# A change to a kernel

A Trainium2 kernel in raw Bass. Each change is traced through the code before it is run; then its result is given, and at the end why.

## The inputs

From the reference program:

~~~python
D_MODEL = 1024
BATCH = 1
SEQ = 256
DEPTH = 1
HEAD_DIM = 64
N_Q_HEADS = D_MODEL // HEAD_DIM
N_KV_HEADS = N_Q_HEADS // 4
Q_PER_KV = N_Q_HEADS // N_KV_HEADS
ATTN_WIDTH = N_Q_HEADS * HEAD_DIM
KV_WIDTH = N_KV_HEADS * HEAD_DIM
WINDOW = 128
ATTN_BLOCK = 128
ROPE_THETA = 10000.0
CONV_WIDTH = D_MODEL
CONV_KERNEL = 3
N_BRANCH = 2
IN_WIDTH = ATTN_WIDTH + 2 * KV_WIDTH + 3 * CONV_WIDTH + N_BRANCH * D_MODEL
N_EXPERTS = 32
TOP_K = 4
D_FF = D_MODEL
SWIGLU_LIMIT = 7.0
SWIGLU_ALPHA = 1.702
MOE_BLOCK = 128
RMS_EPS = 1e-5
kernel_name = "hybrid_swa_shortconv_moe_block"
_drawn_inputs = setup_inputs
def setup_inputs(seed: int = 0) -> dict:
    key = jax.random.key(seed)
    ks = jax.random.split(key, 20)
    f32 = jnp.float32
    nrm = lambda k, shape, s: jax.random.normal(k, shape, f32) * s
    L = DEPTH
    return {
        "x": nrm(ks[0], (BATCH, SEQ, D_MODEL), 1.0),
        "g_mix": 1.0 + nrm(ks[1], (L, D_MODEL), 0.02),
        "w_in": nrm(ks[2], (L, D_MODEL, IN_WIDTH), D_MODEL ** -0.5),
        "b_in": nrm(ks[3], (L, IN_WIDTH), 0.02),
        "sinks": nrm(ks[4], (L, N_Q_HEADS), 0.5),
        "w_conv": nrm(ks[5], (L, CONV_KERNEL, CONV_WIDTH), CONV_KERNEL ** -0.5),
        "w_attn_o": nrm(ks[6], (L, ATTN_WIDTH, D_MODEL), ATTN_WIDTH ** -0.5),
        "w_conv_o": nrm(ks[7], (L, CONV_WIDTH, D_MODEL), CONV_WIDTH ** -0.5),
        "w_out": nrm(ks[8], (L, D_MODEL, D_MODEL), D_MODEL ** -0.5),
        "g_ffn": 1.0 + nrm(ks[9], (L, D_MODEL), 0.02),
        "w_router": nrm(ks[10], (L, D_MODEL, N_EXPERTS), D_MODEL ** -0.5),
        "b_router": nrm(ks[11], (L, N_EXPERTS), 0.01),
        "w_gate": nrm(ks[12], (L, N_EXPERTS, D_MODEL, D_FF), D_MODEL ** -0.5),
        "b_gate": nrm(ks[13], (L, N_EXPERTS, D_FF), 0.02),
        "w_up": nrm(ks[14], (L, N_EXPERTS, D_MODEL, D_FF), D_MODEL ** -0.5),
        "b_up": nrm(ks[15], (L, N_EXPERTS, D_FF), 0.02),
        "w_down": nrm(ks[16], (L, N_EXPERTS, D_FF, D_MODEL), D_FF ** -0.5),
        "b_down": nrm(ks[17], (L, N_EXPERTS, D_MODEL), 0.02),
        "g_final": 1.0 + nrm(ks[18], (D_MODEL,), 0.02),
    }
def setup_inputs(seed=0):
    import zlib
    import numpy as np
    out = dict(_drawn_inputs(seed))
    spreads = {}
    factors = {'sinks': 4.911, 'b_gate': 6.776, 'b_up': 8.0, 'b_down': 6.53, 'g_final': 2.902}
    for name, (base, spread) in spreads.items():
        noise = np.random.default_rng([zlib.crc32(name.encode()), seed]).standard_normal(out[name].shape)
        drawn = base * np.exp(spread * noise) if base else spread * noise
        out[name] = __import__('jax').numpy.asarray(drawn.astype(out[name].dtype))
    for name, factor in factors.items():
        out[name] = (out[name] * factor).astype(out[name].dtype)
    return out
~~~

## The kernel

This version passes the check below. Parts that the changes do not touch are left out, as marked.

~~~python
from contextlib import ExitStack
import concourse.bass as bass
import numpy as np
from concourse import mybir
F32 = mybir.dt.float32
F32R = mybir.dt.float32r
BF16 = mybir.dt.bfloat16
I32 = mybir.dt.int32
U32 = mybir.dt.uint32
ALU = mybir.AluOpType
ACT = mybir.ActivationFunctionType
AX = mybir.AxisListType
P = 128
D = 1024
KB = D // P
T = 256
TT = T // P
HD = 64
NQ = D // HD
NKV = NQ // 4
NE = 32
TOPK = 4
EPS = 1e-5
# ... lines 24 to 30 left out
PW = 256
BQ = D // 4
NIN = 6 * NKV + 2
NP1 = NIN + 12
RING1 = 3
RUN = 4
RUNS = KB // RUN
RING = 40 // RUN
AREAS = RUN // 2
PHYS = [5, 2, 9, 3, 4, 1, 0, 6, 7, 8]
# ... lines 41 to 53 stand in the diff
C_ID, C_COL, C_FIRST = 0, 128, 136
C_TRI, C_ONE = 136, 264
C_IOTA, C_UP = 392, 456
C_SPENT = 520
C_SEL, C_M0, C_M1 = 520, 552, 680
C_COS, C_SIN = 936, 1192
C_W = C_SPENT + D
def shape_constants():
# ... lines 62 to 70 left out
    half = HD // 2
    inv = np.float32(10000.0) ** (-np.arange(half, dtype=np.float32) / np.float32(half))
    ang = np.arange(T, dtype=np.float32)[None, :] * inv[p % half][:, None]
    c[:, C_COS:C_COS + T] = np.cos(ang)
    c[:, C_SIN:C_SIN + T] = np.sin(ang) * np.where(p % HD < half, -1.0, 1.0)[:, None]
# ... lines 76 to 80 left out
class Steps:
    def __init__(self, eng, sem):
        self.eng, self.sem, self.n, self.base = eng, sem, 0, 0
# ... lines 84 to 87 left out
    def begin_loop(self, i, per_turn):
        self.at, self.per_turn, self.before = self.n, per_turn, self.base
        self.base = self.before + i * per_turn
    def end_loop(self, turns):
        assert self.n - self.at == self.per_turn, (self.n - self.at, self.per_turn)
        self.base = self.before
        self.n = self.at + self.per_turn * turns
def hybrid_block(nc, A, out):
    ctx = ExitStack()
    with ctx:
        def sb(name, shape, dt=F32):
            return ctx.enter_context(nc.sbuf_tensor(name, shape, dt))
        def sem(name):
            return ctx.enter_context(nc.semaphore(name))
        ring_at = -(-nc.sbuf_base // 32) * 32
        ring = sb("ring", [P, RING, RUN * D])
        cst = sb("cst", [P, C_W])
        xres = sb("xres", [P, TT, D])
        gbc = sb("gbc", [P, D])
        wr = sb("wr", [P, KB, NE])
        bias3 = sb("bias3", [3 * NE, 2, D], BF16)
        pick = sb("pick", [3 * NE, NE], BF16)
        chosen = sb("chosen", [3 * NE, CW], BF16)
# ... lines 111 to 118 stand in the diff
        small = sb("small", [P, 64])
        tri16 = sb("tri16", [P, 2 * P], BF16)
        pos = sb("pos", [P, TT, NE + 1])
        wgt = sb("wgt", [P, TT, NE + 1])
        Mf = sb("Mf", [P, TT, NE])
        Mb = sb("Mb", [P, TT, NE], BF16)
        cnt = sb("cnt", [P, NE])
        novt = sb("novt", [P, 1], I32)
        psum = ctx.enter_context(nc.psum_tensor("psum", [P, 8, 512], F32))
        def slot(s):
            return ring[:, s // AREAS, (s % AREAS) * KB * PW:(s % AREAS + 1) * KB * PW]
        def parts(name, at, shape):
            return nc.alloc_sbuf_tensor_at(name, shape, F32R, offset=at)
        def at_slot(s):
            return ring_at + s * KB * PW * 4
        normed_at, mt_at = at_slot(16), at_slot(17)
        normed = nc.alloc_sbuf_tensor_at("normed", [P, TT, D], F32, offset=normed_at)
        mt = nc.alloc_sbuf_tensor_at("mt", [P, KB, T], F32, offset=mt_at)
        hh = parts("hh", at_slot(4), [P, 2, KB, T])
        hH, hL = hh[:, 0], hh[:, 1]
# ... lines 139 to 141 left out
        wH, wL = w2[:, :, 0], w2[:, :, 1]
# ... lines 143 to 145 left out
        kz = slot(3).rearrange("p (g h t) -> p g h t", g=NKV, h=2)
# ... lines 147 to 163 left out
        S = work[:, 256:512]
# ... lines 165 to 176 left out
        ysb = work[:, 3584:4096]
        ysq = work[:, 1024:3072].rearrange("p (b n) -> p b n", b=2 * TT)
        guarded = sb("guarded", [P, TT, TOPK + NE])
        lg = guarded[:, :, TOPK:TOPK + NE]
        less4 = work[:, 4840:4840 + TT * (TOPK + NE)].rearrange("p (t e) -> p t e", t=TT)
        top8 = work[:, 4976:4992].rearrange("p (t k) -> p t k", t=TT)
        below = work[:, 4912:4976].rearrange("p (t e) -> p t e", t=TT)
        tops = work[:, 4992:4994]
        more = work[:, 4608:4608 + NK * NE]
        bv = ph1[:, 2688:2688 + PW]
        wT = sb("wT", [NE, T])
        Gr = work[:, 4712:4840].rearrange("p (t c) -> p t c", t=TT)
        Mr0 = work[:, 4994:4996]
        posT = work[0:NE, 4096:4096 + T]
        ovF = work[0:NE, 4360:4360 + NK]
        ovn, ovo = work[0:NE, 4372:4373], work[0:NE, 4373:4374]
        ovE, ovK, ovR = (work[0:NE, 4380 + n * NJ:4380 + (n + 1) * NJ] for n in range(3))
        posO = work[:, 4608:4608 + TT * NJ].rearrange("p (t j) -> p t j", t=TT)
        wgtO = work[:, 4608 + 2 * NJ:4608 + 4 * NJ].rearrange("p (t j) -> p t j", t=TT)
        eid = sb("eid", [1, NJ], I32)
        ident, tri, ones = cst[:, C_ID:C_ID + P], cst[:, C_TRI:C_TRI + P], cst[:, C_ONE:C_ONE + P]
        iota = cst[:, C_IOTA:C_IOTA + CW]
        count_up = cst[:, C_UP:C_UP + CW]
        g1T, bT, wcT, g2T = parT[:, 0:8], parT[:, 8:60], parT[:, 60:84], parT[:, 84:92]
        piece_full = [sem(f"piece_full{s}") for s in range(RING1)]
        slot_full = [sem(f"slot_full{s}") for s in range(RING)]
# ... lines 203 to 209 stand in the diff
        bias_in, bias_cut, bias_rest, bias_out = sem("bias_in"), sem("bias_cut"), sem("bias_rest"), sem("bias_out")
        dve_step, act_step, pool_step = sem("dve_step"), sem("act_step"), sem("pool_step")
        ssq_ready, ms_ready, rstd_ready, normed_ready = (sem("ssq_ready"), sem("ms_ready"), sem("rstd_ready"),
                                                         sem("normed_ready"))
        par_turned, par_ready, x_turned, hT_ready = sem("par_turned"), sem("par_ready"), sem("x_turned"), sem("hT_ready")
# ... lines 215 to 217 left out
        wH_ready, first_high = sem("wH_ready"), sem("first_high")
        wL0_ready, wL1_ready = sem("wL0_ready"), sem("wL1_ready")
        hH_ready, zH_ready, zL_ready, aH_ready = sem("hH_ready"), sem("zH_ready"), sem("zL_ready"), sem("aH_ready")
# ... lines 221 to 245 left out
        gfin_in, x2g_ready, out_done = sem("gfin_in"), sem("x2g_ready"), sem("out_done")
        out_ready = [[sem(f"out_ready{t}{h}") for h in range(2)] for t in range(TT)]
        def pieces(w):
            return w.rearrange("(k p) n -> p k n", p=P)
        w_in, w_ao, w_co, w_o = (pieces(A[n][0]) for n in ("w_in", "w_attn_o", "w_conv_o", "w_out"))
        experts = [A[n].rearrange("l e (p h r) n -> (l e) p h r n", p=P, r=RUN) for n in ("w_gate", "w_up")]
        experts.append(A["w_down"].rearrange("l e (h p r) n -> (l e) p h r n", p=P, r=RUN))
        KCOL, VCOL = D // PW, D // PW + 1
        first = (D + 512) // PW
        CB, CC, CX, GA, GC = (first + 4 * n for n in range(5))
        body_cols = [0, CC, CX, CB, GA, GC]
        def phys(r):
            return PHYS[r]
        def out_bank(i, t):
            n = NIN + 2 * NKV + i
            return n % 3 if t == 0 else {0: 5, NKV - 1: (n + 1) % 3}.get(i, n % 3)
        block = ctx.enter_context(nc.Block())
        @block.sync
        def _(sp):
            def load1(s, src):
# ... lines 266 to 272 stand in the diff
            sp.dma_start(bv, A["b_in"][0:1, VCOL * PW:(VCOL + 1) * PW].partition_broadcast(P)).then_inc(small_in, 16)
            sp.dma_start(snk[:, :], A["sinks"][0:1, :].partition_broadcast(P)).then_inc(small_in, 16)
            sp.dma_start(wr[:, :, :], A["w_router"][0].rearrange("(k p) e -> p k e", p=P)).then_inc(small_in, 16)
            sp.dma_start(brt[:, :], A["b_router"][0:1, :].partition_broadcast(P)).then_inc(small_in, 16)
            sp.dma_start(g2k[:, :], A["g_ffn"][0].rearrange("(p k) -> p k", k=KB)).then_inc(small_in, 16)
# ... lines 278 to 281 left out
            def load_halves(e, p, r, wait):
# ... lines 283 to 286 left out
                for h, (a, b, full) in enumerate(cuts):
                    wait(h)
                    sp.dma_start(ring[:, s, a * D:b * D], src[:, :, a:b, :].rearrange("a p r n -> p (a r n)")).then_inc(full, 16)
            def slot_split(n):
                sp.wait_ge(wL0_ready, n + (1 - RING1))
                sp.wait_ge(wL1_ready, n + (1 - RING1))
            ahead = [(0, 1), (0, 2), (0, 3), (0, 4), (0, 5), (1, 0)]
            with sp.Fori(0, NKV - 1) as i:
                for at, (later, c) in enumerate(ahead):
                    slot_split(i * 6 + (3 + at))
                    load1((3 + at) % RING1, w_in[:, :, bass.ds(i * PW + (body_cols[c] + later) * PW, PW)])
            def place_bias(part):
# ... lines 299 to 302 left out
                for quarter in range(4):
                    sp.dma_start(bias3[(2 - part) * NE:(3 - part) * NE, :, quarter * BQ:(quarter + 1) * BQ],
                                 bcut[quarter:P:4, part, :, :]).then_inc(bias_out, 16)
# ... lines 306 to 309 left out
            for nth, src in enumerate(tail):
# ... lines 311 to 318 left out
                if nth == 3:
                    sp.dma_start(gbc[:, :], A["g_final"].rearrange("(a d) -> a d", a=1).partition_broadcast(P)).then_inc(gfin_in, 16)
                if nth == 8:
                    sp.wait_ge(pT_turned, NKV)
                    for m, name in enumerate(("b_gate", "b_up")):
                        sp.dma_start(bias[:, m, :], A[name][0].rearrange("e (q c) -> (e q) c", c=BQ)).then_inc(bias_in, 16)
                    sp.wait_ge(rotated, NKV + 1)
                    sp.wait_ge(max_ready, NKV)
                    sp.dma_start(bdn, A["b_down"][0]).then_inc(bdn_in, 16)
# ... lines 328 to 344 left out
            def expert_turn(it, first):
                for c in range(UNROLL):
                    def wait(r, s):
# ... lines 348 to 356 left out
                        if not (first and p < RING):
                            sp.wait_ge(weights_used, it * (UNROLL * EP) + (p + 1 - RING))
                        else:
                            for area in range(s * AREAS, (s + 1) * AREAS):
                                if area < RING1:
                                    slot_split(max(n for n in range(NP1) if n % RING1 == area) + RING1)
                                elif area == RING1:
# ... lines 364 to 367 left out
                    load_expert(it * UNROLL + c, c, wait)
            expert_turn(0, True)
            with sp.Fori(1, NE // UNROLL) as it:
                expert_turn(it, False)
            a, b = NE - 2, NE - 1
            pair = [(e, r) for e in (a, b) for r in range(2 * RUNS)] + [(e, r) for e in (a, b) for r in range(2 * RUNS, EP)]
            for nth, (e, r) in enumerate(pair):
# ... lines 375 to 382 left out
            with sp.If(nov > 0):
                sp.wait_ge(ov_dve, 3)
                with sp.Fori(0, nov) as j:
# ... lines 386 to 398 stand in the diff
                return psum[:, b, lo:lo + n]
            def project_T(b, n, par, src, between=None):
                high, low = src
                for m in range(2):
                    if m and between is not None:
                        between()
                    pe.wait_ge(wH_ready, n * 2 + (m + 1))
                    for k in range(KB):
                        for x in (low, high):
                            pe.matmul(bank(b, m * T, T), wH[:, par, m, k, :], x[:, k, :], start=(k == 0 and x is low),
                                      stop=False)
                    pe.wait_ge((wL0_ready, wL1_ready)[m], n + 1)
                    for k in range(KB):
                        mm = pe.matmul(bank(b, m * T, T), wL[:, par, m, k, :], high[:, k, :], start=False, stop=(k == KB - 1))
                    mm.then_inc(blocks_done, 1)
            def project_both(b, n, par, both, between=None):
                for m in range(2):
                    if m and between is not None:
                        between()
                    pe.wait_ge(wH_ready, n * 2 + (m + 1))
                    for k in range(KB):
                        pe.matmul(bank(b[m]).rearrange("p (x t) -> p x t", x=2), wH[:, par, m, k, :], both[:, :, k, :],
                                  start=(k == 0), stop=(k == KB - 1))
                    pe.wait_ge((wL0_ready, wL1_ready)[m], n + 1)
                    for k in range(KB):
                        mm = pe.matmul(bank(b[m], 0, T), wL[:, par, m, k, :], both[:, 0, k, :], start=False, stop=(k == KB - 1),
                                       skip_group_check=True)
                    mm.then_inc(blocks_done, 1)
            def project(b, n, par, src, between=None, late=None, by_rows=None):
                high, low = src
                pe.wait_ge(wH_ready, n * 2 + 2)
                def block(t, ks, within=None):
                    for k, x, w in [(k, x, wH) for k in ks for x in (low, high)] + [(k, high, wL) for k in ks]:
                        if w is wL and k == ks[0]:
                            if t == 0:
                                pe.wait_ge(wL0_ready, n + 1)
                                pe.wait_ge(wL1_ready, n + 1)
                            if within is not None:
                                within()
                        mm = pe.matmul(bank(b[t], t * PW, PW).rearrange("p (m n) -> p m n", m=2),
                                       x[:, k, t * P:(t + 1) * P], w[:, par, :, k, :],
                                       start=(k == 0 and x is low), stop=(k == KB - 1 and w is wL))
# ... lines 441 to 451 left out
                    if t and between is not None:
                        between()
                    mm = block(t, range(KB) if late is None else range(KB - 2, KB))
# ... lines 455 to 462 stand in the diff
            def project_first(banks, src):
# ... lines 464 to 472 stand in the diff
                    pe.wait_ge((wL0_ready, wL1_ready)[m], 1)
                    for k in range(KB):
                        mm = pe.matmul(bank(banks[m], 0, T), wL[:, 0, m, k, :], high[:, k, :], start=False, stop=(k == KB - 1))
                    mm.then_inc(blocks_done, 1)
            pe.wait_ge(kz_ready, 1)
# ... lines 478 to 489 stand in the diff
            with pe.Fori(0, NKV) as i:
                project_both(Q_BANKS, i * 6 + 2, 0, hh)
                project_both(C_BANKS, i * 6 + 3, 1, hh, lambda: pe.wait_ge(bank6_read, i + 1))
                def scores():
                    pe.wait_ge(rotated, i + 2)
                    pe.wait_ge(kcur_ready, i + 1)
                    for m in range(2):
                        for h in range(2):
                            a = slice(64 * h, 64 * h + 64)
                            pe.matmul(bank((3, 7)[h], m * P, P), q[a, m, 0:P], kcur[a, 0:P], start=True, stop=True,
                                      tile_position=(64 * h, 0))
                    for m in range(2):
                        for h in range(2):
                            a = slice(64 * h, 64 * h + 64)
                            mm = pe.matmul(bank(4 + h, m * T, T), q[a, m, P:2 * P], kcur[a, :], start=True,
                                           stop=True, tile_position=(64 * h, 0))
                    mm.then_inc(scores_ready, 1)
                project_T(1, i * 6 + 4, 0, (hH, hL), scores)
                pe.wait_ge(raw_ready, i + 2)
                project_T(2, i * 6 + 5, 1, (hH, hL))
                pe.wait_ge(cc_ready, i + 1)
                project_T(0, i * 6 + 6, 0, (hH, hL))
                pe.wait_ge(p_ready, i + 1)
                for h in range(4):
                    pe.transpose(bank(3, h * P, P), sm[:, h * P:(h + 1) * P], ident)
                for n in range(8):
                    tr = pe.transpose(bank(4 + n // 4, (n % 4) * P, P), sm[:, 512 + n * P:512 + (n + 1) * P], ident)
                tr.then_inc(pT_turned, 1)
# ... lines 518 to 548 left out
            def turn_rows(i, t):
                for k in range(2):
                    at = i * PW + k * P
                    tr = pe.transpose(bank(3 + i % 3, k * T + t * P, P), xres[:, t, at:at + P], ident)
                return tr
            def turn_x1(i):
                pe.wait_ge(x1_ready, i + 1)
                for t in range(TT):
                    tr = turn_rows(i, t)
                tr.then_inc(x1_turned, 1)
# ... lines 559 to 601 left out
            pe.matmul(bank(7, 128, NE), one16, Mb[:, 1, :], start=False, stop=True).then_inc(ranks_ready, 1)
# ... lines 603 to 610 left out
            def turn_xe(nth):
                pe.wait_ge(rows_ready, nth + 1)
                for r in range(RUN):
                    tr = pe.transpose(bank(6, r * P, P), rows.rearrange("p (i r) -> p i r", r=RUN)[:, :, r], ident)
                tr.then_inc(xe_turned, 1)
            def turn_first():
                for half, came in enumerate((rows_half, rows_ready)):
                    pe.wait_ge(came, 1)
                    for r in range(2 * half, 2 * half + 2):
                        tr = pe.transpose(bank(5 + half, r * P, P), rows.rearrange("p (i r) -> p i r", r=RUN)[:, :, r], ident)
                    tr.then_inc((first_turned, xe_turned)[half], 1)
# ... lines 622 to 662 left out
            def turn_weights(j):
                pe.wait_ge(Gw_ready, j + 1)
                for t in range(TT):
                    tr = pe.transpose(bank(4, t * P, P), Gw[:, t, :, :].rearrange("p h c -> p (h c)"), ident)
                tr.then_inc(S_turned, 1)
            def turn_act(j):
                pe.wait_ge(act_ready, j + 1)
                for b in range(4):
                    tr = pe.transpose(bank(5, b * P, P), act_runs[:, b // RUN, :, b % RUN], ident)
                tr.then_inc(act_turned, 1)
            def turn_wgt():
                pe.wait_ge(wgt_ready, 1)
                for t in range(TT):
                    tr = pe.transpose(bank(6, t * P, P)[0:NE], wgt[:, t, 0:NE], ident)
                tr.then_inc(wT_turned, 1)
            def spread_down_bias():
                pe.wait_ge(bdn_in, 16)
                for t in range(TT):
                    for h in range(2):
                        pe.matmul(bank(2 * t + h), wT[:, t * P:(t + 1) * P], bdn[:, h * 512:(h + 1) * 512], start=False,
                                  stop=False, skip_group_check=True).then_inc(scattered, 1)
            def at(j, n):
                return isinstance(j, int) and j == n
            def expert(j, c, uses):
                base = (j - c) * EP if isinstance(j, int) else None
                if at(j, 0):
# ... lines 689 to 692 left out
                if not at(j, 0):
                    pe.wait_ge(S_ready, j)
                wide(4, xe, c * EP, uses, 0, base)
                if at(j, 0):
                    turn_wgt()
                if at(j, 1):
                    residual(0, 1)
                    residual(1, 1)
                wide(5, xe, c * EP + RUNS, uses, 1, base)
                if at(j, 0):
                    pe.wait_ge(wT_ready, 1)
# ... lines 704 to 710 stand in the diff
                if not at(j, 0):
                    gather(j + 1)
                pe.wait_ge(aT_ready, j + 1)
                if not at(j, 0):
# ... lines 715 to 721 left out
            def uses_in(it):
                return lambda p: it * (16 * UNROLL * EP // RING) + 16 * (p // RING + 1)
            def group(it):
                for c in range(UNROLL):
                    expert(it * UNROLL + c, c, uses_in(it))
            def last_pair():
                a, b, base, uses = NE - 2, NE - 1, (NE - 2) * EP, uses_in(NE // UNROLL)
# ... lines 729 to 746 left out
                    turn_weights(b)
                wide(7, aT, 4 * RUNS, uses, None, base, turn_last)
                scatter(b, b)
# ... lines 750 to 759 stand in the diff
            pe.wait_ge(nov_ready, 1)
            nov = pe.value_load(novt[0:1, 0:1], min_val=0, max_val=NJ)
            with pe.If(nov > 0):
                pe.wait_ge(xe_ready, NE)
                for t in range(TT):
                    pe.transpose(psum[0:NE, 6, t * P:(t + 1) * P], pos[:, t, 0:NE], ident)
# ... lines 766 to 773 left out
                for t in range(TT):
                    pe.matmul(bank(6, 352 + t * NJ, NJ), wT[:, t * P:(t + 1) * P], ovE, start=True, stop=True)
                for t in range(TT):
                    pe.matmul(bank(6, 352 + (2 + t) * NJ, NJ), posT[:, t * P:(t + 1) * P], ovE, start=True, stop=False)
                    mm = pe.matmul(bank(6, 352 + (2 + t) * NJ, NJ), ones[0:NE, :], ovK, start=False, stop=True)
                mm.then_inc(ov_pe, 1)
                with pe.Fori(0, nov) as j:
# ... lines 781 to 789 left out
                    turn_weights(j + NE)
                    pe.wait_ge(aT_ready, j + (NE + 1))
                    wide(7, aT, 2 * RUNS, uses, None)
# ... lines 793 to 807 stand in the diff
                    if not fresh:
                        act_e.wait_ge(blocks_done, n * 2 + (m - 3))
                    nc.scalar.copy(wH[:, par, m, :, :],
                                   slot(s).rearrange("p (k n) -> p k n", k=KB)[:, :, m * P:(m + 1) * P],
                                   ).then_inc(wH_ready, rise if m == 0 else 1)
            def split_high_in_turn(i, c):
                split_high(i * 6 + (2 + c), (2 + c) % RING1, i * 32 + 16 * ((2 + c) // RING1 + 1), c % 2)
            act_e.wait_ge(seed_ready, 1)
            nc.scalar.activation(small[:, 57:58], small[:, 56:57], ACT.Square)
            for t in range(TT):
                act_e.wait_ge(x_in[t], 16)
                nc.scalar.activation(normed[:, t, :], xres[:, t, :], ACT.Square,
                                     accum_out=small[:, t:t + 1]).then_inc(ssq_ready, 1)
            act_e.wait_ge(par_ready, 1)
            for k in range(KB):
# ... lines 823 to 832 stand in the diff
            ins.then_inc(raw_ready, 1)
            split_high(3, 0, 16 * 2, 1)
            act_e.wait_ge(kz_ready, 1)
# ... lines 836 to 839 left out
            with act_e.Fori(0, NKV) as i:
# ... lines 841 to 853 left out
                nc.scalar.activation(small[:, 32:40], small[:, 32:40], ACT.Exp)
                for t in range(TT):
                    for h in range(4):
                        n, at = t * 4 + h, (h * P, 512 + h * T)[t]
                        s = sm[:, at:at + (t + 1) * P]
                        ins = nc.scalar.activation(s, s, ACT.Exp, bias=small[:, 16 + n:17 + n],
                                                   accum_out=small[:, 24 + n:25 + n])
# ... lines 861 to 919 left out
            for i in range(NKV):
                if i < NKV - 2:
                    split_piece(n + i + 2)
                for t in range(TT):
# ... lines 924 to 927 left out
                    nc.scalar.activation(squares[TT * i + t], xres[:, t, i * PW:(i + 1) * PW], ACT.Square,
                                         accum_out=small[:, 12 + 4 * t + i:13 + 4 * t + i]).then_inc(ssq_ready, 1)
# ... lines 930 to 957 left out
            with act_e.Fori(1, NE // UNROLL) as it:
                for c in range(UNROLL):
# ... lines 960 to 963 left out
                    take_y(it * (UNROLL * EP) + (c + 1) * EP)
# ... lines 965 to 975 left out
            with act_e.If(nov > 0):
                with act_e.Fori(0, nov) as j:
# ... lines 978 to 981 left out
            for b in range(2 * TT):
                act_e.wait_ge(scattered, nov * 4 + (4 * NE + b + 1))
                nc.scalar.activation(ysq[:, b, :], psum[:, b, :], ACT.Square, scale=D ** -0.5,
                                     accum_out=small[:, 44 + b:45 + b]).then_inc(ssq_ready, 1)
            for t, h in ((0, 0), (0, 1), (1, 0)):
                act_e.wait_ge(rstd_ready, RSTD0 + t + 1)
# ... lines 988 to 1002 stand in the diff
                    ins = v.tensor_copy(swp[a:a + 32, :, :], raw[b:b + 32, :, :])
                steps.link(ins)
                cos = cst[:, C_COS:C_COS + T].unsqueeze(1).broadcast_to([P, 2, T])
                sin = cst[:, C_SIN:C_SIN + T].unsqueeze(1).broadcast_to([P, 2, T])
                v.tensor_tensor(dst, raw, cos, ALU.mult)
# ... lines 1008 to 1021 stand in the diff
                    v.tensor_tensor(wL[:, par, m, :, :], slot(s).rearrange("p (k n) -> p k n", k=KB)[:, :, m * P:(m + 1) * P],
                                    wH[:, par, m, :, :].bitcast(F32), ALU.subtract).then_inc(done, 1)
            def split_low_in_turn(i, c):
                split_both(i * 6 + (2 + c), (2 + c) % RING1, c % 2)
            v.memset(small[:, 56:57], 1.0).then_inc(seed_ready, 1)
            v.memset(u[:, :, 0:2], 0.0)
# ... lines 1028 to 1053 stand in the diff
            dve.wait_ge(blocks_done, 4)
            dve.wait_ge(small_in, 16 * 5)
            v.tensor_tensor(V, psum[:, 6, :].rearrange("p (t c) -> p t c", t=TT), bv.unsqueeze(1).broadcast_to([P, TT, PW]),
                            ALU.add).then_inc(bank6_read, 1)
            for h in range(2):
                ins = v.tensor_copy(sinks.rearrange("p (i h m) -> p i h m", h=2, m=2)[:, :, h, :],
                                    snk.rearrange("p (i m h) -> p i h m", h=2, m=2)[:, :, h, :])
            steps.link(ins)
# ... lines 1062 to 1068 stand in the diff
                dve.wait_ge(q_low, i * 2 + 2)
                v.tensor_tensor(raw, psum[:, Q_BANKS[0]:Q_BANKS[1] + 1, 0:T], raw, ALU.add).then_inc(raw_ready, 1)
                dve.wait_ge(raw_ready, i + 2)
                rotate(q)
                split_low_in_turn(i, 2)
                for b in range(2):
                    dve.wait_ge(cc_low, i * 2 + (b + 1))
                    ins = v.tensor_tensor(ccs[:, b, :], psum[:, C_BANKS[b], 0:T], ccs[:, b, :], ALU.add)
# ... lines 1077 to 1081 left out
                for h in range(2):
                    v.scalar_tensor_tensor(s0[:, 2 * h:2 * h + 2, :], psum[:, (3, 7)[h], 0:T].rearrange("p (m s) -> p m s", m=2),
                                           HD ** -0.5, cst[:, C_M0:C_M0 + P].unsqueeze(1).broadcast_to([P, 2, P]), ALU.mult,
                                           ALU.add)
                steps.link(v.scalar_tensor_tensor(
                    s1, psum[:, 4:6, :].rearrange("p b (h s) -> p (b h) s", h=2), HD ** -0.5,
                    cst[:, C_M1:C_M1 + T].unsqueeze(1).broadcast_to([P, 4, T]), ALU.mult, ALU.add))
                v.tensor_reduce(small[:, 8:12], s0, AX.X, ALU.max)
                steps.link(v.tensor_reduce(small[:, 12:16], s1, AX.X, ALU.max))
                mx = small[:, 8:16].rearrange("p (t h) -> p t h", t=TT)
# ... lines 1092 to 1094 left out
                v.tensor_scalar(small[:, 16:24], small[:, 8:16], -1.0, None, ALU.mult).then_inc(max_ready, 1)
# ... lines 1096 to 1115 left out
                v.tensor_tensor(s1, s1, small[:, 44:48].unsqueeze(2).broadcast_to([P, 4, T]), ALU.mult).then_inc(p_ready, 1)
# ... lines 1117 to 1126 left out
                v.tensor_tensor(aL[:, bass.ds(i * 2, 2), :].rearrange("p m t -> p (m t)"), psum[:, 6, :],
                                aH[:, bass.ds(i * 2, 2), :].rearrange("p m t -> p (m t)").bitcast(F32),
                                ALU.subtract).then_inc(bank6_read, 1)
# ... lines 1130 to 1134 left out
            for i in range(NKV):
                if i:
                    dve.wait_ge(merged_ready, i)
                if i == 1:
                    dve.wait_ge(bias_cut, 1)
                    v.tensor_tensor(bias, bias, bcut[:, 0, :, :], ALU.subtract).then_inc(bias_rest, 1)
                if i == 2:
                    dve.wait_ge(bias_cut, 2)
                    dve.wait_ge(bias_rest, 1)
                    v.tensor_tensor(bcut[:, 2, :, :], bias, bcut[:, 1, :, :], ALU.subtract).then_inc(bias_rest, 1)
                for gate, tmp in ((gc, raw), (ga, swp)):
# ... lines 1146 to 1152 left out
                    v.tensor_tensor(flat(tmp), summed, flat(gate[:, 2 * i:2 * i + 2, :]), ALU.mult).then_inc(branch_read, 1)
                    n += 1
                dve.wait_ge(branch_read, 2 * (i + 1))
                v.tensor_tensor(raw, raw, swp, ALU.add).then_inc(msum_ready, 1)
                dve.wait_ge(mH_ready, i + 1)
                v.tensor_tensor(mL[:, 2 * i:2 * i + 2, :], raw, mH[:, 2 * i:2 * i + 2, :].bitcast(F32),
                                ALU.subtract).then_inc(merged_ready, 1)
# ... lines 1160 to 1163 left out
            def mean_rows(t):
                dve.wait_ge(ssq_ready, SSQ0 - 1 + t)
                v.scalar_tensor_tensor(small[:, 8 + t:9 + t], sums[:, t, NKV - 1:NKV], 1.0 / D, small[:, 6 + t:7 + t], ALU.mult,
                                       ALU.add).then_inc(ms_ready, 1)
# ... lines 1168 to 1176 left out
            for i in range(NKV):
# ... lines 1178 to 1194 left out
                if i == NKV - 2:
                    dve.wait_ge(ssq_ready, 2 + 2 * (NKV - 1))
# ... lines 1197 to 1206 left out
            v.tensor_tensor(below, lg, top8[:, :, 0:1].broadcast_to([P, TT, NE]), ALU.subtract).then_inc(shifted_ready, 1)
# ... lines 1208 to 1233 left out
            def swiglu(j, used):
# ... lines 1235 to 1241 left out
                v.scalar_tensor_tensor(act, uc, 1.0, gm, ALU.add, ALU.mult).then_inc(act_ready, 1)
# ... lines 1243 to 1249 left out
            def take_xe(nth):
                dve.wait_ge(xe_turned, nth + 1)
                for h in range(RUNS):
                    to, turned, gain = gained(h)
                    ins = v.tensor_tensor(to, turned, gain.unsqueeze(2).broadcast_to([P, RUN, CW]), ALU.mult)
                ins.then_inc(xe_ready, 1)
            for half in range(2):
                dve.wait_ge((first_turned, xe_turned)[half], 1)
                rs = slice(2 * half, 2 * half + 2)
                v.tensor_tensor(xe.rearrange("p (h r) c -> p h r c", h=RUNS)[:, :, rs],
                                psum[:, 5 + half, :].rearrange("p (r h c) -> p h r c", r=RUN, h=RUNS)[:, :, rs],
                                g2k.rearrange("p (h r) -> p h r", h=RUNS)[:, :, rs].unsqueeze(3).broadcast_to([P, RUNS, 2, CW]),
                                ALU.mult).then_inc((xe_half, xe_ready)[half], 1)
# ... lines 1263 to 1267 left out
            v.tensor_copy(novt[:, :], small[:, 54:55]).then_inc(nov_ready, 1)
# ... lines 1269 to 1289 left out
            with dve.If(nov > 0):
# ... lines 1291 to 1295 left out
                v.tensor_reduce(ovn, ovF, AX.X, ALU.add).then_inc(ov_dve, 1)
# ... lines 1297 to 1305 left out
                v.tensor_copy(small[:, 61:62], small[:, 0:1]).then_inc(ov_dve, 1)
# ... lines 1307 to 1321 left out
            def times_gain(b):
                dve.wait_ge(ssq_ready, SSQ0 + b + 1)
                t, at = b // 2, slice((b % 2) * 512, (b % 2 + 1) * 512)
                v.tensor_tensor(normed[:, t, at], psum[:, b, :], gbc[:, at], ALU.mult).then_inc(x2g_ready, 1)
            def mean_square(t):
                dve.wait_ge(ssq_ready, SSQ0 + 2 * t + 2)
                v.tensor_scalar(small[:, 48 + t:49 + t], small[:, 44 + 2 * t:45 + 2 * t], small[:, 45 + 2 * t:46 + 2 * t], EPS,
                                ALU.add, ALU.add).then_inc(ms_ready, 1)
# ... lines 1330 to 1335 left out
            v.scalar_tensor_tensor(normed[:, 1, 512:D], psum[:, 3, :], small[:, 53:54], gbc[:, 512:D], ALU.mult,
                                   ALU.mult).then_inc(out_ready[1][1], 1)
        @block.gpsimd
        def _(pool):
            g = nc.gpsimd
            g.memset(kz, 0.0).then_inc(kz_ready, 1)
            pool.wait_ge(cst_in, 16)
            for t in range(TT):
                pool.wait_ge(ms_ready, t + 1)
# ... lines 1345 to 1358 stand in the diff
                for c in range(1, 7):
                    if c == 4:
                        pool.wait_ge(scores_ready, i + 1)
# ... lines 1362 to 1365 left out
                    if c == 5:
                        pool.wait_ge(zH_ready, i + 1)
                        g.tensor_tensor(zL[:, bass.ds(i * 2, 2), :], ycv, zH[:, bass.ds(i * 2, 2), :].bitcast(F32),
                                        ALU.subtract).then_inc(zL_ready, 1)
            for t in range(TT):
                pool.wait_ge(ms_ready, 3 + t)
                g.tensor_tensor(small[:, 10 + t:11 + t], small[:, 8 + t:9 + t], cst[:, C_COL + 1:C_COL + 2],
# ... lines 1373 to 1379 left out
            with pool.Fori(1, NE) as j:
# ... lines 1381 to 1388 left out
            for t in range(TT):
                pool.wait_ge(ms_ready, RSTD0 + t + 1)
# ... lines 1391 to 1408 left out
~~~

## The check

Each version is built for the chip and then run in the instruction-level simulator with its race detector on. The run must end, and the outputs must be finite and agree with the reference within bounds. A version can fail by a data race, a semaphore race, a deadlock, NaN or inf, wrong values, a read of memory that it has not written, or a refusal by the build. The simulator fills memory that was never written with NaN and refuses most reads of bytes that still belong to an earlier tile.

## Change 1, to the kernel above

~~~diff
--- before.py
+++ after.py
@@ -41,13 +41,12 @@
 EARLY = 5
 EP = 3 * RUNS
 UNROLL = 5
-MID = NE // UNROLL // 2
 FREED = (0, 1, 4)
 LAST = NE * EP - 1
 HALVED = (EP, *(RING + p for p in FREED), LAST - 3, LAST - 2, LAST - 1, LAST)
 SSQ0 = 2 + 2 * NKV
 RSTD0 = 4
-WARM, KEEP_WARM = 4, 2
+WARM, KEEP_WARM = 3, 1
 PAIRS = ((4, 5), (0, 1), (2, 3))
 Q_BANKS, C_BANKS = (2, 3), (0, 6)
 assert EP * UNROLL % RING == 0 and NE % UNROLL == 2
@@ -111,8 +110,9 @@
         g2k = sb("g2k", [P, KB])
         work_at = -(-nc.sbuf_base // 32) * 32
         work = sb("work", [P, 5120])
-        params = sb("params", [92, P])
+        params = sb("params", [84, P])
         parT = sb("parT", [P, 92])
+        mix_rows = work[0:8, 3072:3200]
         snk = sb("snk", [P, NQ])
         sinks = sb("sinks", [P, NQ])
         brt = sb("brt", [P, NE])
@@ -203,7 +203,9 @@
         weights_used = sem("weights_used")
         half_full, half_used = [sem(f"half_full{p}") for p in HALVED], sem("half_used")
         quarter_full = sem("quarter_full")
+        first_in = sem("first_in")
         x_in = [sem(f"x_in{t}") for t in range(TT)]
+        mix_in = sem("mix_in")
         par_in, cst_in, rest_in, small_in = sem("par_in"), sem("cst_in"), sem("rest_in"), sem("small_in")
         seed_ready = sem("seed_ready")
         picked, pick_ready = sem("picked"), sem("pick_ready")
@@ -266,7 +268,10 @@
                 sp.dma_start(slot(s).rearrange("p (k n) -> p k n", k=KB), src).then_inc(piece_full[s], 16)
             for t in range(TT):
                 sp.dma_start(xres[:, t, :], A["x"][0, t * P:(t + 1) * P, :]).then_inc(x_in[t], 16)
-            load1(0, w_in[:, :, KCOL * PW:(KCOL + 1) * PW])
+            for half, full in enumerate((first_in, piece_full[0])):
+                ks = slice(4 * half, 4 * half + 4)
+                sp.dma_start(slot(0).rearrange("p (k n) -> p k n", k=KB)[:, ks],
+                             w_in[:, ks, KCOL * PW:(KCOL + 1) * PW]).then_inc(full, 16)
             load1(1, w_in[:, :, VCOL * PW:(VCOL + 1) * PW])
             load1(2, w_in[:, :, 0:PW])
             sp.dma_start(cst[:, C_FIRST:C_W], A["constants"][:, C_FIRST:C_W]).then_inc(rest_in, 16)
@@ -386,13 +391,11 @@
                     sp.wait_ge(ysb_ready, j + NE)
                     e = sp.value_load(eid[0:1, bass.ds(j, 1)], min_val=0, max_val=NE - 1)
                     load_expert(e, 0, lambda r, s: True)
-            for t in range(TT):
-                h0 = (0, 512)[t]
-                if t == 0:
-                    sp.wait_ge(out_ready[t][0], 1)
-                sp.wait_ge(out_ready[t][1], 1)
-                sp.dma_start(out[0, t * P:(t + 1) * P, h0:D], normed[:, t, h0:D]).then_inc(out_done, 16)
-            sp.wait_ge(out_done, 16 * 3)
+            for t, h in ((0, 0), (0, 1), (1, 1), (1, 0)):
+                sp.wait_ge(out_ready[t][h], 1)
+                at = slice(h * 512, (h + 1) * 512)
+                sp.dma_start(out[0, t * P:(t + 1) * P, at], normed[:, t, at]).then_inc(out_done, 16)
+            sp.wait_ge(out_done, 16 * 4)
         @block.tensor
         def _(pe):
             def bank(b, lo=0, n=512):
@@ -455,8 +458,9 @@
                 mm.then_inc(blocks_done, 2)
             def turn_normed(done):
                 for t in range(TT):
-                    pe.wait_ge(normed_ready, t + 1)
                     for k in range(KB):
+                        if k % 2 == 0:
+                            pe.wait_ge(normed_ready, 4 * t + k // 2 + 1)
                         tr = pe.transpose(bank(3 + k // 2, (k % 2) * T + t * P, P), normed[:, t, k * P:(k + 1) * P], ident)
                         if t == TT - 1 and k % 2:
                             tr.then_inc(done, 1)
@@ -464,9 +468,9 @@
                 high, low = src
                 for k in range(KB):
                     pe.wait_ge(hT_ready, k + 1)
+                    if k % 4 == 0:
+                        pe.wait_ge(first_high, k // 4 + 1)
                     for m in range(2):
-                        if k == 0:
-                            pe.wait_ge(first_high, m + 1)
                         for x in (low, high):
                             pe.matmul(bank(banks[m], 0, T), wH[:, 0, m, k, :], x[:, k, :], start=(k == 0 and x is low), stop=False)
                 for m in range(2):
@@ -478,12 +482,14 @@
             for n in range(WARM):
                 pe.matmul(bank(2), kz[:, 0, 0, 0:P], kz[:, 0, :, :].rearrange("p h t -> p (h t)"), start=True, stop=True)
             pe.wait_ge(cst_in, 16)
-            pe.wait_ge(par_in, 64)
-            pe.transpose(bank(7, 0, 92), params[:, :], ident[0:92, 0:92]).then_inc(par_turned, 1)
+            pe.wait_ge(mix_in, 16)
+            pe.transpose(bank(7, 0, 8), mix_rows, ident[0:8, 0:8]).then_inc(par_turned, 1)
             turn_normed(x_turned)
+            pe.wait_ge(par_in, 48)
+            pe.transpose(bank(2, 0, 84), params[:, :], ident[0:84, 0:84]).then_inc(par_turned, 1)
             pe.wait_ge(kz_ready, 1)
             for n in range(KEEP_WARM):
-                pe.matmul(bank(2), kz[:, 0, 0, 0:P], kz[:, 0, :, :].rearrange("p h t -> p (h t)"), start=True, stop=True)
+                pe.matmul(bank(0), kz[:, 0, 0, 0:P], kz[:, 0, :, :].rearrange("p h t -> p (h t)"), start=True, stop=True)
             pe.wait_ge(par_ready, 1)
             project_first((7, 1), (hH, hL))
             project((6, 6), 1, 1, (hH, hL))
@@ -704,7 +710,7 @@
                     gather(j + 1)
                 else:
                     scatter(j, j)
-                if at(j, MID * UNROLL + 1):
+                if at(j, UNROLL - 1):
                     spread_down_bias()
                 turn_act(j)
                 turn_weights(j)
@@ -750,10 +756,7 @@
                 pe.wait_ge(aT_ready, b + 1)
                 wide(7, aT_last, 5 * RUNS, uses, None, base)
             group(0)
-            with pe.Fori(1, MID) as it:
-                group(it)
-            group(MID)
-            with pe.Fori(MID + 1, NE // UNROLL) as it:
+            with pe.Fori(1, NE // UNROLL) as it:
                 group(it)
             last_pair()
             scatter(NE, NE)
@@ -793,15 +796,11 @@
                     scatter(j + (NE + 1), j + (NE + 1))
         @block.scalar
         def _(act_e):
+            act_e.dma_start(mix_rows, A["g_mix"][0].rearrange("(r c) -> r c", c=P)).then_inc(mix_in, 16)
             act_e.dma_start(cst[:, 0:C_FIRST], A["constants"][:, 0:C_FIRST]).then_inc(cst_in, 16)
-            act_e.dma_start(params[0:8, :], A["g_mix"][0].rearrange("(r c) -> r c", c=P)).then_inc(par_in, 16)
-            act_e.dma_start(params[8:60, :], A["b_in"][0].rearrange("(r c) -> r c", c=P)).then_inc(par_in, 16)
-            act_e.dma_start(params[60:84, :], A["w_conv"][0].rearrange("j (r c) -> (j r) c", c=P)).then_inc(par_in, 16)
-            act_e.dma_start(params[84:92, :], A["g_ffn"][0].rearrange("(r c) -> r c", c=P)).then_inc(par_in, 16)
-            def square_sums(col):
-                for t in range(TT):
-                    nc.scalar.activation(normed[:, t, :], xres[:, t, :], ACT.Square,
-                                         accum_out=small[:, col + t:col + t + 1]).then_inc(ssq_ready, 1)
+            act_e.dma_start(params[0:52, :], A["b_in"][0].rearrange("(r c) -> r c", c=P)).then_inc(par_in, 16)
+            act_e.dma_start(params[52:76, :], A["w_conv"][0].rearrange("j (r c) -> (j r) c", c=P)).then_inc(par_in, 16)
+            act_e.dma_start(params[76:84, :], A["g_ffn"][0].rearrange("(r c) -> r c", c=P)).then_inc(par_in, 16)
             def split_high(n, s, uses, par, fresh=False, rise=1):
                 act_e.wait_ge(piece_full[s], uses)
                 for m in range(2):
@@ -823,10 +822,10 @@
                 act_e.wait_ge(x_turned, k // 2 + 1)
                 nc.scalar.activation(hH[:, k, :], psum[:, 3 + k // 2, (k % 2) * T:(k % 2 + 1) * T], ACT.Copy,
                                      scale=g1T[:, k:k + 1]).then_inc(hH_ready, 1)
-            act_e.wait_ge(first_high, 2)
             split_high(1, 1, 16, 1, fresh=True, rise=3)
             split_high(2, 2, 16, 0)
             act_e.wait_ge(blocks_done, 2)
+            act_e.wait_ge(par_ready, 2)
             for b in range(2):
                 ins = nc.scalar.activation(raw[:, b, :], psum[:, (7, 1)[b], 0:T], ACT.Identity,
                                            bias=bT[:, 2 * KCOL + b:2 * KCOL + b + 1])
@@ -988,15 +987,10 @@
                 act_e.wait_ge(x2g_ready, 2 * t + h + 1)
                 done = normed[:, t, h * 512:(h + 1) * 512]
                 nc.scalar.activation(done, done, ACT.Copy, scale=small[:, 52 + t:53 + t]).then_inc(out_ready[t][h], 1)
-            act_e.wait_ge(out_ready[1][0], 1)
-            act_e.dma_start(out[0, P:2 * P, 0:512], normed[:, 1, 0:512]).then_inc(out_done, 16)
         @block.vector
         def _(dve):
             v = nc.vector
             steps = Steps(dve, dve_step)
-            def ms(col):
-                v.tensor_scalar(small[:, col + 2:col + 4], small[:, col:col + 2], 1.0 / D, EPS, ALU.mult,
-                                ALU.add).then_inc(ms_ready, 1)
             def rotate(dst):
                 for quarter in range(4):
                     a, b = 32 * quarter, 32 * (quarter ^ 1)
@@ -1008,14 +1002,9 @@
                 steps.link(v.tensor_tensor(swp, swp, sin, ALU.mult))
                 v.tensor_tensor(dst, dst, swp, ALU.add).then_inc(rotated, 1)
             def split_low(n, par):
-                if isinstance(n, int) and n == 0:
-                    dve.wait_ge(first_high, 2)
-                else:
-                    dve.wait_ge(wH_ready, n * 2 + 2)
-                s = (n if isinstance(n, int) else par[0]) % RING1
-                p2 = n % 2 if isinstance(n, int) else par[1]
-                v.tensor_tensor(wL[:, p2, 1, :, :], slot(s).rearrange("p (k n) -> p k n", k=KB)[:, :, P:2 * P],
-                                wH[:, p2, 1, :, :].bitcast(F32), ALU.subtract).then_inc(wL1_ready, 1)
+                dve.wait_ge(first_high, 2)
+                v.tensor_tensor(wL[:, par, 1, :, :], slot(n).rearrange("p (k n) -> p k n", k=KB)[:, :, P:2 * P],
+                                wH[:, par, 1, :, :].bitcast(F32), ALU.subtract).then_inc(wL1_ready, 1)
             def split_both(n, s, par):
                 for m, done in enumerate((wL0_ready, wL1_ready)):
                     dve.wait_ge(wH_ready, n * 2 + (m + 1))
@@ -1028,26 +1017,38 @@
             v.memset(guarded[:, :, 0:TOPK], MASKED)
             v.memset(pos[:, :, NE:NE + 1], 0.0)
             v.memset(wgt[:, :, NE:NE + 1], 0.0)
-            for t in range(TT):
+            def first_weights(half):
+                ks = slice(4 * half, 4 * half + 4)
+                dve.wait_ge((first_in, piece_full[0])[half], 16)
+                v.tensor_copy(wH[:, 0, :, ks, :].rearrange("p m k n -> p k m n"),
+                              slot(0).rearrange("p (k m n) -> p k m n", k=KB, m=2)[:, ks]).then_inc(first_high, 1)
+            def mean_rows_in(t):
                 dve.wait_ge(ssq_ready, t + 1)
                 v.tensor_scalar(small[:, 2 + t:3 + t], small[:, t:t + 1], 1.0 / D, EPS, ALU.mult, ALU.add).then_inc(ms_ready, 1)
+            mean_rows_in(0)
             for t in range(TT):
                 dve.wait_ge(rstd_ready, t + 1)
-                v.tensor_scalar(normed[:, t, :], xres[:, t, :], small[:, 4 + t:5 + t], None, ALU.mult).then_inc(normed_ready, 1)
-            dve.wait_ge(par_turned, 1)
-            v.tensor_copy(parT[:, :], psum[:, 7, 0:92]).then_inc(par_ready, 1)
-            dve.wait_ge(piece_full[0], 16)
-            for m in range(2):
-                v.tensor_copy(wH[:, 0, m, :, :],
-                              slot(0).rearrange("p (k n) -> p k n", k=KB)[:, :, m * P:(m + 1) * P]).then_inc(first_high, 1)
+                for quarter in range(4):
+                    at = slice(quarter * PW, (quarter + 1) * PW)
+                    v.tensor_scalar(normed[:, t, at], xres[:, t, at], small[:, 4 + t:5 + t], None, ALU.mult).then_inc(normed_ready, 1)
+                    if t == 0 and quarter == 1:
+                        mean_rows_in(1)
+                if t == 0:
+                    dve.wait_ge(par_turned, 1)
+                    v.tensor_copy(parT[:, 0:8], psum[:, 7, 0:8]).then_inc(par_ready, 1)
+            first_weights(0)
             dve.wait_ge(par_ready, 1)
             for k in range(KB):
-                dve.wait_ge(hH_ready, 2 * (k // 2) + 2)
+                if k == 2:
+                    first_weights(1)
+                dve.wait_ge(hH_ready, k + 1)
                 v.scalar_tensor_tensor(hL[:, k, :], psum[:, 3 + k // 2, (k % 2) * T:(k % 2 + 1) * T], g1T[:, k:k + 1],
                                        hH[:, k, :].bitcast(F32), ALU.mult, ALU.subtract).then_inc(hT_ready, 1)
-            split_low(0, None)
-            split_low(1, None)
-            split_low(2, None)
+            dve.wait_ge(par_turned, 2)
+            v.tensor_copy(parT[:, 8:92], psum[:, 2, 0:84]).then_inc(par_ready, 1)
+            split_low(0, 0)
+            for n in (1, 2):
+                split_both(n, n, n % 2)
             dve.wait_ge(raw_ready, 1)
             dve.wait_ge(rest_in, 16)
             rotate(kT)
@@ -1062,7 +1063,6 @@
             v.tensor_tensor(wr[:, :, :], wr[:, :, :], g2T.unsqueeze(2).broadcast_to([P, KB, NE]), ALU.mult)
             v.tensor_copy(pick[:, :], cst[0:3 * NE, C_SEL:C_SEL + NE]).then_inc(pick_ready, 1)
             steps.link(v.tensor_copy(tri16[:, :], cst[:, C_TRI:C_TRI + 2 * P]))
-            dve.wait_ge(wL0_ready, 3)
             with dve.Fori(0, NKV) as i:
                 steps.begin_loop(i, 10)
                 split_low_in_turn(i, 1)
@@ -1345,14 +1345,10 @@
                 g.tensor_tensor(small[:, 4 + t:5 + t], small[:, 2 + t:3 + t], cst[:, C_COL + 1:C_COL + 2],
                                 ALU.pow).then_inc(rstd_ready, 1)
             def split_low(n, s, par):
-                if isinstance(n, int) and n == 0:
-                    pool.wait_ge(first_high, 1)
-                else:
-                    pool.wait_ge(wH_ready, n * 2 + 1)
+                pool.wait_ge(first_high, 2)
                 g.tensor_tensor(wL[:, par, 0, :, :], slot(s).rearrange("p (k n) -> p k n", k=KB)[:, :, 0:P],
                                 wH[:, par, 0, :, :].bitcast(F32), ALU.subtract).then_inc(wL0_ready, 1)
-            for n in range(3):
-                split_low(n, n, n % 2)
+            split_low(0, 0, 0)
             pool.wait_ge(kz_ready, 5)
             g.tensor_copy(kcur, kd[:, 0, :]).then_inc(kcur_ready, 1)
             with pool.Fori(0, NKV) as i:
~~~

### Trace

1. Hunks, in order.
 - Constants: `MID` goes; `WARM, KEEP_WARM` become 3 and 1.
 - `params` shrinks to 84 rows; `mix_rows = work[0:8, 3072:3200]` is new.
 - New semaphores are `first_in` and `mix_in`.
 - SP loads slot 0 as two halves, on `first_in` and `piece_full[0]`.
 - Output DMAs become four, all on SP, with a final wait of 64.
 - `turn_normed` waits per quarter on `normed_ready`.
 - `project_first` waits on `first_high` at k = 0 and 4.
 - PE transposes `mix_rows` into bank 7 and `params` into bank 2; the keep-warm matmul moves to bank 0.
 - `spread_down_bias` moves to expert 4, and the expert loop becomes one Fori.
 - ACT DMAs are re-cut; one `first_high` wait is removed and `par_ready` 2 added; the output DMA is removed.
 - DVE: `ms` is removed, `split_low` is narrowed, and `first_weights`, `mean_rows_in`, quartered normed and two `parT` copies are added. The hL wait is loosened, `split_both` takes n = 1 and 2, and `dve.wait_ge(wL0_ready, 3)` is removed.
 - Pool: `split_low` runs for n = 0 only.

2. `mix_rows`. The ACT-queue DMA writes 8 x 128 values and increments `mix_in` by 16. PE waits `mix_in` 16 before `pe.transpose(bank(7, 0, 8), mix_rows, ident[0:8, 0:8])`. Input is [8,128], output [128,8], identity 8x8. The bytes are written before the read. The printed `work` views near it are `ysq` (ends at 3072) and `ysb` (starts at 3584), which miss 3072:3200. Some views of `work` are left out, so nothing further is claimed.

3. `params`. The rows are 0:52, 52:76 and 76:84, and three DMAs give 48, which PE waits for. The transpose gives columns 0:84 of bank 2, copied to `parT[:, 8:92]`. bT at 8:60, wcT at 60:84 and g2T at 84:92 line up. `parT[:, 0:8]` comes from bank 7. ACT reads g1T after `par_ready` 1, and bT after the added `par_ready` 2. Both increments come from DVE in order. This closes.

4. Normed quarters. DVE increments `normed_ready` four times per row tile. PE waits `4 * t + k // 2 + 1`: t=0,k=0 needs 1; t=0,k=6 needs 4; t=1,k=0 needs 5; t=1,k=6 needs 8. Quarter q covers columns 256q to 256q+255, which are k = 2q and 2q+1. Does `mean_rows_in(1)`, placed after t=0 quarter 1, stall anything? It needs `ssq_ready` 2 from ACT, whose squares need only the x DMAs and `seed_ready`, which DVE raises before this. Then Pool raises `rstd_ready` 2. For t=0 DVE waits `par_turned` 1; PE issues that transpose before `turn_normed`, so there is no cycle.

   ACT writes its squares into `normed[:, t, :]`. The quarter writes follow `rstd_ready` t+1, which follows `ms_ready` and `ssq_ready`, so they are ordered.

5. First weights. Half 0 waits `first_in` 16 and half 1 waits `piece_full[0]` 16; each copies k 0:4 or 4:8 for both m and increments `first_high`. PE at k=0 needs 1 and at k=4 needs 2. DVE issues half 1 at its k=2, after hT 1 and 2. PE at k=4 also needs `hT_ready` 5, which comes later. No deadlock. ACT's `split_high(3, 0, 16 * 2, 1)` needs 32 on `piece_full[0]`: 16 from half 1 and 16 from the next load. The count holds.

6. hL. DVE now waits `hH_ready` k+1 instead of `2 * (k // 2) + 2`. After k=0, ACT may read bank 3 columns 256:512 while DVE reads bank 3 columns 0:256. The Trainium skill's page "PSUM — Partial Sum Buffer" counts a ScalarE read beside a VectorE read of one bank and quadrant as a collision. Nothing orders those two.

   By rough timing: `x_turned` 1 needs only normed quarter 0 of t=1, and ACT starts then. DVE still has three quarters and the 1024-element `first_weights(0)`, and later `first_weights(1)`. ACT should usually be ahead by a bank. This is a real exposure on the chip, but both accesses are reads and an overlap in the run is only possible.

7. Banks. `parT` reads bank 2 on DVE; PE next writes bank 2 in `project_both(Q_BANKS, 2, ...)`, after waits for n=1 low parts that DVE produces after the copy. `project_first` writes bank 7 only after `par_ready` 1. The keep-warm matmul in bank 0 has no printed concurrent reader.

8. Low halves, the changed producers. Before the change, Pool made all three `wL0_ready` increments for n = 0, 1, 2, and DVE waited `wL0_ready` 3 before its loop took over that semaphore. Now:
 - Pool: `pool.wait_ge(first_high, 2)`, then `split_low(0, 0, 0)`, one increment for n=0.
 - DVE: `split_low(0, 0)` increments only `wL1_ready`. Then `split_both(1, 1, 1)` waits `wH_ready` 3 and increments `wL0_ready`.

   Can the DVE increment land before Pool's? `wH_ready` reaches 3 from ACT's `split_high(1, 1, 16, 1, fresh=True, rise=3)`, which waits only `piece_full[1]` because `fresh` skips `blocks_done`. ACT's and DVE's earlier waits (`par_ready`, `x_turned`, `hH_ready`, `par_turned` 2) lead to PE, DVE, ACT and DMA work. The only Pool results in that chain are the two `rstd_ready` increments, issued before Pool's split. No path leads from Pool's n=0 subtraction to DVE's n=1 increment.

9. Waits that meet it. `project_first` does `pe.wait_ge((wL0_ready, wL1_ready)[m], 1)`, for m=0 `wL0_ready` 1, then reads `wL[:, 0, 0]`, which Pool writes. Value 1 can come from Pool (n=0) or from DVE (n=1, which wrote `wL[:, 1, 0]`). SP's `slot_split(3)` likewise waits `wL0_ready` 1 and then reloads slot 0, which Pool may still be reading.

   For n=2, `split_high(2, 2, 16, 0)` waits `blocks_done` 1, so that increment follows PE's first block and does not compete for value 1. The n=1 one does.

10. Likely timing of step 8. After `first_high` 2 Pool has one 1024-element two-input operation. DVE has six hL operations, a copy, one low split and then the m=0 split. Pool should usually come first and values would come out right, but the ordering is by duration only. A race detector needs no wrong value to report it. The removed `dve.wait_ge(wL0_ready, 3)` was the handover wait between the two engines, and no other line does its work.

11. Output. The four (t,h) pairs cover both tiles; each waits its own `out_ready`, and `out_done` totals 64. ACT raises out_ready[1][0] without needing SP. Closes.

12. Experts. `at(j, UNROLL - 1)` is expert 4 in `group(0)`, where j is an int. Fori(1, 6) covers the other groups, so the down-bias matmuls run once with the same total of `scattered` increments. The four land earlier in the count, and the left-out code that consumes it cannot be judged here. `bdn` is guarded by `bdn_in`, and `wT` by `wT_ready` at expert 0.

13. Weighing. The `wL0_ready` handover is unordered on every schedule: the wait for 1 can be satisfied by two engines' increments. The shared-bank reads of step 6 come earlier in the program, but they are read against read and probably do not overlap. The forecast is a semaphore race on `wL0_ready`, with a PSUM bank conflict as the alternative.

Verdict before the run: it fails with a semaphore race (chance of passing: 7 in 100).

### Result

The version failed with a data race.

~~~text
PsumBankConflict: PSUM bank conflict (core 0): DVE READ(psum) and the earlier Activation READ(psum) both use PSUM bank 3, partitions 0-31, and nothing orders them: the earlier instruction is Activation instruction #10 and engine DVE is only synchronized with Activation instructions through #9.
Prior Instruction I-2921 : ACT Activation wait:S[x_turned]>=1 out=[dt.float32r@hh_51_set+256:[[4096, 128], [1, 256]]] in=[dt.float32@psum_set+1792:[[4096, 128], [1, 256]], 0, dt.float32@parT_set+1:[[92, 128], [1, 1]], 0] func=ActivationFunctionType.Copy  update:S[hH_ready]++1
Current Instruction I-3517 : DVE TensorScalarPtr wait:S[hH_ready]>=1 out=[dt.float32r@hh_51_set+2048:[[4096, 128], [1, 256]]] in=[dt.float32@psum_set+1536:[[4096, 128], [1, 256]], dt.float32@parT_set:[[92, 128], [1, 1]], dt.float32@hh_51_set:[[4096, 128], [1, 256]]] op0=AluOpType.mult reverse0=False op1=AluOpType.subtract reverse1=False apply_transpose=False is_tensor_scalar_addr=False is_scalar_tensor_tensor=True is_tensor_tensor_scan=False negate_second_output=False  update:S[hT_ready]++1
~~~

## Trying a fix

Step 6 found it: I-3517 is DVE's k = 0 read at psum+1536 after `hH_ready` 1; I-2921 is ACT's k = 1 read at psum+1792, same bank 3. The pair wait must return. Steps 8 and 9's `wL0_ready` handover also needs DVE to wait for Pool.

~~~diff
--- before.py
+++ after.py
@@ -1042,5 +1042,5 @@
                 if k == 2:
                     first_weights(1)
-                dve.wait_ge(hH_ready, k + 1)
+                dve.wait_ge(hH_ready, 2 * (k // 2) + 2)
                 v.scalar_tensor_tensor(hL[:, k, :], psum[:, 3 + k // 2, (k % 2) * T:(k % 2 + 1) * T], g1T[:, k:k + 1],
                                        hH[:, k, :].bitcast(F32), ALU.mult, ALU.subtract).then_inc(hT_ready, 1)
@@ -1048,4 +1048,5 @@
             v.tensor_copy(parT[:, 8:92], psum[:, 2, 0:84]).then_inc(par_ready, 1)
             split_low(0, 0)
+            dve.wait_ge(wL0_ready, 1)
             for n in (1, 2):
                 split_both(n, n, n % 2)
~~~

Both ACT reads of a bank now finish before either DVE read. Pool's increment of `wL0_ready` precedes DVE's, so a wait for 1 means the n = 0 low half is written. Pool needs only `first_high` 2, raised earlier by DVE, so no cycle appears. The remaining risk lies in left-out lines: the `work` views over `mix_rows`, and waits on `scattered` that the four earlier increments may disturb. These look less likely to fail than to hold. Chance of passing: 72 in 100.

The patched version passed the check.

The pass confirms that the restored `hH_ready` count and the added `wL0_ready` wait together leave no reported conflict or race. It does not test the `wL0_ready` line alone, and the patched version was not run on a chip. The patch cures both faults in the program's order. It gives up the overlap of DVE's first `hL` operation on a bank with ACT's second read there; the rest of the change stays. The forecast's weighing of `work` and `scattered` guessed at left-out lines.

## Why change 1 failed

The deciding rule is in the Trainium skill's page "PSUM — Partial Sum Buffer": a ScalarE read beside a VectorE read of one bank and quadrant is a collision, even at disjoint columns. Before the change, `2 * (k // 2) + 2` kept each even k behind both ACT reads of its bank.

A chip would be exposed too: overlapping reads raise `PSUM_COLLISION` and mostly return wrong data. Whether they overlap in a given execution was not run.

The trace in hindsight. Step 6 found the exact pair and wrote "Nothing orders those two". It then discounted it with "ACT should usually be ahead by a bank" and "only possible", and step 13 repeated "probably do not overlap". That estimate was unchecked, and duration is not order. The two faults were held to different standards, since step 10 rightly said that a race detector needs no wrong value. The bank conflict was equally certain, and step 13 itself placed it earlier in the program. That should have decided the verdict for the bank conflict, a data race, and not for the semaphore race.

Steps 8 and 9 named a second fault, the unordered `wL0_ready` increments of Pool and DVE. The code supports it, but the failing run stopped earlier and did not show it, and no run had the bank conflict mended alone. In the patched version `dve.wait_ge(wL0_ready, 1)` before `split_both` makes Pool's increment the first.

Step 8 also misstated that the two `rstd_ready` increments are the only Pool results in the chain; PE waits for Pool's `kz_ready` too. That memset is issued earlier, so the conclusion stands.

To carry over. When a wait between two engines that access PSUM is loosened or removed, check whether the accesses that it kept apart share a bank and quadrant. Unordered accesses of two different engines there count as a conflict, two reads included, and estimated durations do not order them.
